# A change to a kernel

A Trainium2 kernel in raw Bass. Each change is traced through the code before it is run; then its result is given, and at the end why.

## The inputs

From the reference program:

~~~python
D_MODEL = 1024
BATCH = 1
SEQ = 1024
DEPTH = 2
N_MEM = 256
EPS = 1e-6
CHUNK = 64
CONV_W = 4
GLA_HEADS = 4
GLA_DK = 64
GLA_DV = 128
GLA_KEY = GLA_HEADS * GLA_DK
GLA_VAL = GLA_HEADS * GLA_DV
GLA_GATE_RANK = 16
GLA_GATE_NORM = 16.0
LRU_WIDTH = D_MODEL // 2
LRU_BLOCKS = 4
LRU_BLOCK = LRU_WIDTH // LRU_BLOCKS
LRU_C = 8.0
AB_IN = 2 * GLA_KEY + 2 * GLA_VAL + GLA_GATE_RANK + 2 * LRU_WIDTH
AB_MIX = GLA_VAL + LRU_WIDTH
GDN_HEADS = 8
GDN_DK = 128
GDN_DV = 128
GDN_KEY = GDN_HEADS * GDN_DK
GDN_VAL = GDN_HEADS * GDN_DV
GDN_CONV_CH = 2 * GDN_KEY + GDN_VAL
GDN_IN = GDN_CONV_CH + GDN_VAL + 2 * GDN_HEADS
XA_HEADS = 4
XA_DH = D_MODEL // XA_HEADS
D_FF = 4 * D_MODEL
N_EVEN = (DEPTH + 1) // 2
N_ODD = DEPTH // 2
kernel_name = "hybrid_gla_rglru_gdn_memxattn_block"
F32 = jnp.float32
~~~

The reference program's inputs, by name, type and shape:

~~~text
x: float32 [1, 1024, 1024]
mem: float32 [1, 256, 1024]
mix_pre_g: float32 [2, 1024]
mix_post_g: float32 [2, 1024]
ab_w_in: float32 [1, 1024, 2576]
gla_gk_w2: float32 [1, 16, 256]
gla_gk_b: float32 [1, 256]
gla_norm_g: float32 [1, 128]
lru_conv_w: float32 [1, 4, 512]
lru_conv_b: float32 [1, 512]
lru_w_a: float32 [1, 4, 128, 128]
lru_b_a: float32 [1, 512]
lru_w_x: float32 [1, 4, 128, 128]
lru_b_x: float32 [1, 512]
lru_lambda: float32 [1, 512]
ab_w_out: float32 [1, 1024, 1024]
gdn_w_in: float32 [1, 1024, 4112]
gdn_conv_w: float32 [1, 4, 3072]
gdn_a_log: float32 [1, 8]
gdn_dt_bias: float32 [1, 8]
gdn_norm_g: float32 [1, 128]
gdn_w_out: float32 [1, 1024, 1024]
xa_pre_g: float32 [2, 1024]
xa_mem_g: float32 [2, 1024]
xa_post_g: float32 [2, 1024]
xa_w_q: float32 [2, 1024, 1024]
xa_w_kv: float32 [2, 1024, 2048]
xa_w_o: float32 [2, 1024, 1024]
mlp_pre_g: float32 [2, 1024]
mlp_post_g: float32 [2, 1024]
mlp_w1: float32 [2, 1024, 4096]
mlp_w2: float32 [2, 4096, 1024]
~~~

## The kernel

This version passes the check below. Parts that the changes do not touch are left out, as marked.

~~~python
from contextlib import ExitStack
import concourse.bass as bass
from concourse import mybir
F32 = mybir.dt.float32
F32R = mybir.dt.float32r
U8 = mybir.dt.uint8
ALU = mybir.AluOpType
ACT = mybir.ActivationFunctionType
AX_X = mybir.AxisListType.X
ds = bass.ds
P = 128
D = 1024
SEQ = 1024
KT = D // P
HALF = 512
# ... lines 16 to 18 left out
LEVELS = 7
# ... lines 20 to 24 left out
GDN_H = 8
# ... lines 26 to 34 left out
class Steps:
    AHEAD = 2
    def __init__(self, sem, names):
        self.sem, self.names, self.next = sem, names.split(), 0
    def credit(self, eng):
        self.eng = eng
        eng.sem_inc(self.sem, self.AHEAD * len(self.names))
    def at(self, name, i=0):
        return (i + self.AHEAD) * len(self.names) + (self.names.index(name) + 1)
    def done(self, ins, name, i=None):
        assert self.names[self.next] == name, (self.names[self.next], name)
        self.next = (self.next + 1) % len(self.names)
        ins.then_inc(self.sem, 1)
        if i is not None:
            self.eng.wait_ge(self.sem, self.at(name, i))
class Chain:
    def __init__(self, eng, sem):
        self.eng, self.sem, self.base, self.k = eng, sem, 0, 0
# ... lines 53 to 66 left out
        self.slot, self.prev, self.nth, self.after, self.lag = [], [], [], [], []
        self.at, self.by_hand = {}, set()
        self.ring, self.last, self.held, self.count = 0, {}, {}, {}
    def unit(self, width=1):
        if width == 2:
            self.ring += self.ring % 2
        banks = tuple((self.ring + k) % 4 for k in range(width))
        self.ring += width
        self.need.append(max(self.last.get(b, -1) for b in banks))
        for b in banks:
            self.last[b] = len(self.banks)
        self.banks.append(banks)
        return len(self.banks) - 1
# ... lines 80 to 95 left out
        plan.at[name] = (len(plan.slot), len(plan.banks))
# ... lines 97 to 133 left out
def build(nc, xT, memT, wstream, lru_w, gk_w2, pvec_in, consts_in, masks_in, outT):
# ... lines 135 to 137 left out
    with ExitStack() as ctx:
        def place(name, offset, shape, dt):
            return nc.alloc_sbuf_tensor_at(name, shape, dt, offset=base + offset)
        def sem(name):
            return ctx.enter_context(nc.semaphore(name))
# ... lines 143 to 152 left out
        masks = place("masks", 124416, [P, 2 * LEVELS + 2, P], U8)
        pvec = place("pvec", 126464, [P, N_COL + 2], F32)
        small = place("small", 127520, [P, 320], F32)
        sq = place("sq", 128800, [P, HALF], F32)
        work = place("work", WORK, [P, 20, SEQ], F32)
        hid = place("hid", WORK + 8 * UNIT, [P, MLP_T, 2, SEQ], F32R)
        hidf = place("hidf", WORK + 8 * UNIT, [P, MLP_T, 2, SEQ], F32)
        memhl = place("memhl", WORK + 12 * UNIT, [P, 2, KT * N_MEM], F32R)
        ps = ctx.enter_context(nc.psum_tensor("ps", [P, 8, HALF], F32))
# ... lines 162 to 168 stand in the diff
            return flat(work[:, t:t + n, :])
        def heads(t, n=GDN_H):
            return unit(t)[:, 0:n * P].rearrange("p (h n) -> p h n", h=n)
# ... lines 172 to 177 left out
        def bank(b, n=1):
            return flat(ps[:, b:b + n, :])
        def out_of(u):
            return bank(plan.banks[u][0], len(plan.banks[u]))
        E = [slice(e * HALF, (e + 1) * HALF) for e in range(2)]
# ... lines 183 to 190 left out
        def over(ap, n):
            return ap.unsqueeze(2).to_broadcast([P, ap.shape[1], n])
        def every(ap, n):
            return ap.unsqueeze(1).to_broadcast([P, n, ap.shape[1]])
# ... lines 195 to 203 left out
        act_chain, dve_chain = sem("act_chain"), sem("dve_chain")
# ... lines 205 to 222 left out
        gprep = Steps(sem("gla_prep"), "sub")
        gpool = Steps(sem("gla_pool"), "E")
        gsel = Steps(sem("gla_select"), "m0 L0 m1 L1 m2 L2 m3 L3 S")
        gexp = Steps(sem("gla_exp"), "exp stage")
        gev = Steps(sem("gla_evac"), "tr o")
        gpe = Steps(sem("gla_pe"), "tr L0 L1 L2 L3 o s")
# ... lines 229 to 234 left out
            sem("ba_t"), sem("ba_copy"), sem("ba_sig"), sem("ba_x"), sem("ba_exp"), sem("ba_g"), sem("ba_cum"),
            sem("ba_done"))
        inv = range(LEVELS - 1)
# ... lines 238 to 248 stand in the diff
        HEADS = [(0, 0), (1, 0), (0, 1), (1, 1), (2, 0), (3, 0), (2, 1), (3, 1)]
        READY = {"mix0": 0, "out0": KT, "xq0": 2 * KT, "xo0": 4 * KT, "mlp0": 5 * KT, "mix1": 7 * KT, "xq1": 9 * KT,
# ... lines 251 to 265 left out
        gla = {
# ... lines 267 to 275 left out
            "decay": [small[:, 308 + 2 * j:310 + 2 * j].unsqueeze(2) for j in range(2)],
        }
        gs = {name: small[:, 128 + 8 * k:128 + 8 * k + n] for name, k, n in
              (("rkq", 0, 16), ("dec", 2, 8), ("gd", 3, 8), ("egl", 4, 8), ("gl", 5, 8), ("egt", 6, 8), ("g", 7, 8),
               ("ro", 8, 8), ("oss", 9, 8), ("nb", 10, 8), ("bt", 11, 8), ("beg", 12, 8), ("rqs", 13, 8), ("egs", 14, 8))}
        def halves(ap, level):
            half = CH >> (level + 1)
            v = ap.rearrange("p h (n s t) -> p h n s t", s=2, t=half)
            return v[:, :, :, 0, :], v[:, :, :, 1, :]
# ... lines 285 to 290 stand in the diff
            half = CH >> (lv + 1)
            return ap.rearrange("p h (n s t) -> p h n s t", s=2, t=half)[:, :, :, 1, :]
        def gdn_chunks(link, prepare, finish, both, per):
# ... lines 294 to 340 left out
        def _(pool):
            def gla_prepare(c, j):
# ... lines 343 to 345 left out
                for level in range(LEVELS):
                    b_lo, b_up = halves(b, level)
                    e_lo, e_up = halves(e[:, level], level)
                    ref = b_lo[:, :, :, b_lo.shape[3] - 1:b_lo.shape[3]].to_broadcast(list(b_lo.shape))
                    tt(e_lo, ref, b_lo, ALU.subtract)
                    tt(e_up, b_up, ref, ALU.subtract)
                gprep.done(tt(e[:, 7], b[:, :, CH - 1:CH].to_broadcast([P, 2, CH]), b, ALU.subtract), "sub")
# ... lines 353 to 356 left out
                for level in range(LEVELS):
# ... lines 358 to 361 left out
            def gdn(p):
                pool.wait_ge(pact.sem, pact.at("L", p))
                ppool.done(nc.gpsimd.tensor_tensor(heads(5), heads(5), over(gs["nb"], CH), ALU.mult), "L")
                pool.wait_ge(fpe.sem, fpe.at("su", p - 1))
                ppool.done(nc.gpsimd.tensor_tensor(unit(18), unit(4), unit(0), ALU.mult), "qg")
                pool.wait_ge(pact.sem, pact.at("sc", p))
                pool.wait_ge(pdve.sem, pdve.at("kn", p))
                ppool.done(nc.gpsimd.tensor_tensor(heads(17), heads(7), over(gs["dec"], P), ALU.mult), "kd")
# ... lines 370 to 384 left out
        def _(eng):
# ... lines 386 to 388 left out
            def met():
                eng.sem_inc(act_waits, 1)
            def split_hi(n, arrived=0):
# ... lines 392 to 395 left out
                A(whi[s][:], wraw[s][:], ACT.Copy).then_inc(w_hi, 1)
# ... lines 397 to 421 left out
            def epilogue(u, t, e):
# ... lines 423 to 425 left out
                A(uh(t, e), out_of(u), ACT.Copy).then_inc(evac, 1)
            def hi(b, t, e, gain, k0):
                eng.wait_ge(h_new, 16 * b + 8 * e + t + 1)
                A(ph(t, 0, e), hh(t, e), ACT.Copy, scale=col(gain, k0 + t)).then_inc(hi_ready, 1)
# ... lines 430 to 466 left out
            def mem_norm_end(layer):
                eng.wait_ge(mem_stat, layer + 1)
                link(A(small[:, 0:N_MEM], bank(7)[:, 0:N_MEM], ACT.Ln, scale=1.0 / D, bias=eps_col))
                A(small[:, 0:N_MEM], small[:, 0:N_MEM], ACT.Exp, scale=-0.5).then_inc(mem_rstd, 1)
                eng.wait_ge(mem_n, layer + 1)
                A(memhl[:, 0, :], unit(8, 2), ACT.Copy).then_inc(mem_hi, 1)
            def first_parts():
                for t in range(KT):
                    eng.wait_ge(x_tile_in[t], 16)
                    A(part(t, 0), tile(hres, t), ACT.Copy, scale=col("mix_pre_g", t)).then_inc(hi_ready, 1)
                    first_square(tile(hres, t), t)
            def mixer_out(layer):
# ... lines 479 to 489 left out
                for k in range(2 * KT):
                    splits(u + k)
                    eng.wait_ge(unit_done, u + k + 1)
                    A(kv[:, k, :], out_of(u + k)[:, 0:N_MEM], ACT.Copy).then_inc(evac, 1)
# ... lines 494 to 504 left out
            def attention(layer):
# ... lines 506 to 516 left out
                def transposed(i):
                    eng.wait_ge(xa_t, k8 + i + 1)
                    A(pt, bank(6, 2), ACT.Copy).then_inc(xa_pt, 1)
                def result(i):
# ... lines 521 to 523 left out
                    A(act[:, 2 * h:2 * h + 2, 0, E[e]], work[:, 2 * h:2 * h + 2, E[e]], ACT.Copy).then_inc(hi_ready, 1)
# ... lines 525 to 561 left out
            def hidden(u, k, h0, g=0, per=0):
# ... lines 563 to 565 left out
                A(hid[:, t, 0, E[e]], hidf[:, t, 1, E[e]], ACT.Copy).then_inc(hid_hi, 1)
# ... lines 567 to 613 left out
            def mixer0():
# ... lines 615 to 642 left out
                for t in range(LRU_T):
                    eng.wait_ge(lru_in, t + 1)
                    A(unit(t), R(t), ACT.Exp, scale=small[:, 300 + t:301 + t])
                    A(R(t), R(t), ACT.Tanh, scale=small[:, 304 + t:305 + t]).then_inc(lru_decay, 1)
# ... lines 647 to 653 left out
                for t in range(GLA_H):
                    splits(ub + 4 + t)
                    eng.wait_ge(evac, ub + 4 + t + 1)
# ... lines 657 to 662 stand in the diff
                    eng.wait_ge(gpe.sem, gpe.at("L3", c - 2))
                    eng.wait_ge(gprep.sem, gprep.at("sub", c))
                    eng.wait_ge(gsel.sem, gsel.at("S", c - 2))
# ... lines 666 to 670 left out
                    met()
                    A(vs, work[:, 8:12, ds(c * CH, CH)], ACT.Copy)
                    A(gla["QS"][j], work[:, 4:6, ds(c * CH, CH)], ACT.Copy)
                    gexp.done(A(ks, work[:, 6:8, ds(c * CH, CH)], ACT.Copy), "stage", c)
                def finish(c, j):
                    eng.wait_ge(gpe.sem, gpe.at("tr", c))
                    A(gla["ktok"], bank(5)[:, 0:2 * P].rearrange("p (h n) -> p h n", h=2), ACT.Copy)
                    gev.done(A(gla["vtok"], bank(4).rearrange("p (h n) -> p h n", h=4), ACT.Copy), "tr", c)
                    eng.wait_ge(gpe.sem, gpe.at("o", c))
                    met()
                    gev.done(A(work[:, 8:12, ds(c * CH, CH)], bank(6).rearrange("p (h n) -> p h n", h=4), ACT.Copy),
# ... lines 682 to 685 left out
                eng.wait_ge(gsel.sem, gsel.at("S", NCH - 1))
# ... lines 687 to 697 left out
                for h in range(GLA_H):
                    eng.wait_ge(o_n, h + 1)
                    A(part(LRU_T + h, 0), unit(8 + h), ACT.Copy).then_inc(hi_ready, 1)
                split_hi(plan.at["out0"][0] + 3)
                eng.wait_ge(act_ready, 2 * KT)
            def mixer1():
# ... lines 704 to 739 left out
                beta = small[:, 64:128].rearrange("p (c h) -> p c h", c=NCH)
                ba = unit(9)[:, 0:128].rearrange("p (c k) -> p c k", c=NCH)
                A(beta, ba[:, :, 0:GDN_H], ACT.Sigmoid).then_inc(ba_sig, 1)
# ... lines 743 to 748 left out
                link.loop(GDN_H - 3, 0, lambda i: body(2, i))
                count["split"] += 4 * (GDN_H - 4)
                body(7)
                def in_dram(kind):
                    done = 16 + 32 * GDN_H
                    eng.wait_ge(stored[kind in (1, 2)], done - 16 if kind in (0, 1) else done)
                def load(kind, c):
                    eng.dma_start(heads(kind), qkvz[kind, :, :, ds(c * CH, CH)].rearrange("h p n -> p h n")) \
                        .then_inc(loaded[kind], 16)
                def loads(p):
                    eng.wait_ge(pdve.sem, pdve.at("at", p - 1))
# ... lines 760 to 762 left out
                def squares(p):
                    eng.wait_ge(ppe.sem, ppe.at(f"x{LEVELS - 2}1", p - 1))
                    eng.wait_ge(pdve.sem, pdve.at("dg", p))
                    eng.wait_ge(loaded[1], 16 * p + 16)
                    pact.done(A(unit(7), unit(1), ACT.Square), "sqk", p)
                    eng.wait_ge(loaded[0], 16 * p + 16)
                    pact.done(A(unit(14), unit(0), ACT.Square), "sqq", p)
                    eng.wait_ge(ppe.sem, ppe.at("nrm", p))
                    link(A(gs["rkq"], bank(4)[:, 0:16], ACT.Ln, bias=eps_col))
                    pact.done(A(gs["rkq"], gs["rkq"], ACT.Exp, scale=-0.5), "rk", p)
                def new_values(c):
                    eng.wait_ge(fpe.sem, fpe.at("vn", c))
                    fact.done(A(unit(16), bank(6, 2), ACT.Copy), "vn", c)
                def decays(p):
                    eng.wait_ge(pdve.sem, pdve.at("m", p))
                    pact.done(A(unit(4), bank(0, 2), ACT.Exp), "eg", p)
                    pact.done(A(unit(5), unit(5), ACT.Exp), "L", p)
                    pact.done(A(unit(6), unit(6), ACT.Exp, scale=-1.0), "LT", p)
                    A(gs["dec"], gs["gd"], ACT.Exp)
                    A(gs["egl"], gs["gl"], ACT.Exp)
                    pact.done(A(gs["egt"], gs["g"], ACT.Exp), "sc", p)
                    eng.wait_ge(ppe.sem, ppe.at("knt", p))
                    pact.done(A(unit(8), bank(2, 2), ACT.Copy), "knt", p)
                def output_squares(c):
                    eng.wait_ge(fdve.sem, fdve.at("o1", c))
                    eng.wait_ge(fpe.sem, fpe.at("su", c))
                    fact.done(A(unit(16), unit(19), ACT.Square), "osq", c)
                def output_rms(c):
# ... lines 791 to 799 stand in the diff
                        ms = slice(2 * g, 2 * g + 2)
                        eng.wait_ge(ppe.sem, ppe.at(f"q{n}{g}", p))
                        if last:
                            copy = A(Qt[:, ms, :], bank(2 * g)[:, 128 * g:128 * g + 128]
                                     .rearrange("p (m n) -> p m n", m=2), ACT.Copy)
                        else:
                            copy = A(Qc[:, :, ms, :], ps[:, 2 * g:2 * g + 2, 64 * g:64 * g + 64]
                                     .rearrange("p t (m n) -> p t m n", m=2), ACT.Copy)
                        pact.done(copy, f"q{n}{g}", p)
                        eng.wait_ge(ppe.sem, ppe.at(f"t{n}{g}", p))
                        pact.done(A(Xc[:, ms, :], bank(4 + g)[:, 256 * g:256 * g + 256]
                                    .rearrange("p (m n) -> p m n", m=2), ACT.Copy), f"t{n}{g}", p)
                    if last:
                        for r, at in T64:
                            copy = A(heads(13)[r, :, at], Zc[r], ACT.Copy)
                        pact.done(copy, "zd", p)
                def result_hi(c):
                    eng.wait_ge(fdve.sem, fdve.at("res", c))
                    met()
                    fact.done(A(act[:, :, 0, ds(c * CH, CH)], heads(19), ACT.Copy), "hi", c)
                def prepare(p):
                    for kind in (1, 0, 2):
                        in_dram(kind)
# ... lines 823 to 829 stand in the diff
                            loads(p + 1)
                    in_dram(3)
                def both(c, more):
                    load(3, c)
                    squares(c + 1)
# ... lines 835 to 841 stand in the diff
                            output_rms(c)
                            if more:
                                loads(c + 2)
# ... lines 845 to 849 left out
                def finish(c):
                    load(3, c)
                    new_values(c)
                    output_squares(c)
# ... lines 854 to 859 stand in the diff
            for t in range(KT):
                eng.dma_start(hres[:, t, :], xT[:, t, :]).then_inc(x_tile_in[t], 16)
            eng.dma_start(unit(10), lru_w).then_inc(lruw_in, 16)
            eng.dma_start(small[0:16, 0:256], gk_w2).then_inc(lruw_in, 16)
            eng.dma_start(unit(14, 2), masks_in.rearrange("p m n -> p (m n)")).then_inc(mask_in, 16)
            eng.wait_ge(const_in, 32)
            eng.wait_ge(cols_set, 2)
# ... lines 867 to 872 stand in the diff
            mixer0()
            for layer in range(2):
                if layer:
# ... lines 876 to 880 left out
        def _(eng):
            V = nc.vector
            TT, TS, STT = V.tensor_tensor, V.tensor_scalar, V.scalar_tensor_tensor
            link = Chain(eng, dve_chain)
            count = {"sq": 0, "adds": 0, "normed": 0, "split": 0}
            def met():
                eng.sem_inc(dve_waits, 1)
# ... lines 888 to 935 left out
            def first_lo():
                link(V.memset(unit(SSQ), 0.0))
# ... lines 938 to 956 left out
            def log1p(e, out, s, s2):
                link(TS(s, e, 2.0, None, ALU.add))
                link(V.reciprocal(s, s))
# ... lines 960 to 1023 left out
            def attention(layer):
# ... lines 1025 to 1047 left out
                def output(i):
                    h, e = HEADS[i]
                    eng.wait_ge(xa_v, k8 + i + 1)
                    V.tensor_copy(work[:, 2 * h:2 * h + 2, E[e]], ps[:, 6:8, :]).then_inc(xa_o, 1)
# ... lines 1052 to 1119 left out
            def mlp(layer):
# ... lines 1121 to 1132 left out
                def total(u, k, g=0, per=0, first=False):
                    t, e = k % 8, k // 8
                    eng.wait_ge(unit_done, per * g + (u + 8 + k + 1))
                    if first:
                        V.tensor_copy(uh(t, e), out_of(u + 8 + k)).then_inc(evac, 1)
# ... lines 1138 to 1207 left out
            def decay_rates():
# ... lines 1209 to 1214 left out
                TS(small[:, 304:308], small[:, 288:292], LRU_C, None, ALU.mult).then_inc(lru_lam, 1)
            def mixer0():
# ... lines 1217 to 1238 left out
                def gla_gate(hp):
# ... lines 1240 to 1245 left out
                    def scan(c):
                        b = gk[:, ds(c * CH, CH)]
                        V.tensor_tensor_scan(b, ones, b, 0.0, ALU.mult, ALU.add).then_inc(gk_cum, 1)
# ... lines 1249 to 1283 left out
                def finish(c, j):
# ... lines 1285 to 1291 left out
                    for pair in range(4):
                        eng.wait_ge(gpe.sem, gpe.at(f"L{pair}", c))
                        met()
                        for lv in range(2):
                            mask = masks[:, 2 * pair + lv, :].unsqueeze(1).unsqueeze(1).to_broadcast([P, 2, 2, CH])
                            data = ps[:, 2 * (pair % 2):2 * (pair % 2) + 2, lv * W2:(lv + 1) * W2] \
                                .rearrange("p a (b n) -> p a b n", b=2)
                            gsel.done(V.copy_predicated(at4, mask, data), f"L{pair}" if lv else f"m{pair}", c)
                            if not lv:
                                met()
                    eng.wait_ge(gpe.sem, gpe.at("s", c))
                    eng.wait_ge(gsel.sem, gsel.at("S", c - 1))
# ... lines 1304 to 1311 left out
                for t in range(LRU_T):
                    V.tensor_copy(part(t, 0), unit(t)).then_inc(hi_ready, 1)
# ... lines 1314 to 1326 left out
            def mixer1():
# ... lines 1328 to 1373 left out
                V.tensor_copy(grid(0, 16), heads_of(bank(4, 2))[:, :, 0:16]).then_inc(ba_copy, 1)
                eng.wait_ge(ba_copy, 1)
                dt = pvec[:, COL["gdn_dt_bias"]:COL["gdn_dt_bias"] + 8]
                TT(grid(128), grid(0, 16)[:, :, 8:16], every(dt, NCH), ALU.add).then_inc(ba_x, 1)
# ... lines 1378 to 1382 left out
                link(TT(grid(320), grid(320), every(grids[:, 256:264], NCH), ALU.mult))
                TS(grids[:, 512:576], grids[:, 320:384], -1.0, None, ALU.mult).then_inc(ba_g, 1)
                link.loop(GDN_H - 3, 9, lambda i: body(2, i))
                count["split"] += 4 * (GDN_H - 4)
                body(7)
                eng.wait_ge(silu_done, 3 * GDN_H + 3)
                eng.wait_ge(ba_cum, 1)
# ... lines 1390 to 1401 stand in the diff
                    V.tensor_copy(gs["egs"], gs["egl"])
                    TS(gs["rqs"], gs["rkq"][:, 8:16], float(P) ** -0.5, None, ALU.mult)
                    V.tensor_copy(gs["g"], small[:, ds(p * GDN_H, GDN_H)])
                    link(V.tensor_copy(gs["bt"], small[:, ds(p * GDN_H + 64, GDN_H)]))
                    TS(gs["nb"], gs["bt"], -1.0, None, ALU.mult)
                    pdve.done(TT(g, every(ident, GDN_H), over(gs["g"], CH), ALU.mult), "dg", p)
                def rhs(c):
                    on_pe(fpe, "ks", c)
                    link(TT(heads(19), heads_of(bank(6, 2)), over(gs["beg"], P), ALU.mult))
                    fdve.done(TT(unit(9), unit(9), unit(19), ALU.subtract), "r", c)
                def differences(p):
                    on_pe(ppe, "grow", p)
                    grow = heads_of(bank(0, 2))
                    V.tensor_copy(gs["gl"], grow[:, :, CH - 1:CH].rearrange("p h o -> p (h o)"))
# ... lines 1416 to 1418 left out
                    pdve.done(TS(unit(6), unit(4), 0.0, None, ALU.max), "m", p)
                def keys(p):
                    on_pe(ppe, "kt", p)
                    on_act(pact, "rk", p)
                    pdve.done(TT(heads(7), heads_of(bank(2, 2)), over(gs["rkq"][:, 0:8], P), ALU.mult), "kn", p)
                def values_(p):
                    on_pe(ppe, "vt", p)
                    pdve.done(TT(heads(9), heads_of(bank(4, 2)), over(gs["bt"], P), ALU.mult), "vb", p)
                def output_state(c, su_bank=0):
                    on_pe(fpe, "o", c)
                    fdve.done(TT(heads(19), heads_of(bank(6, 2)), over(gs["rqs"], P), ALU.mult), "o1", c)
                    link(TT(S, S, over(gs["egs"], P), ALU.mult))
# ... lines 1431 to 1439 stand in the diff
                    link(TT(LT, LT, every(masks[:, CAUSAL, :], GDN_H), ALU.mult))
                def output_squares(c):
                    on_act(fact, "osq", c)
                    fdve.done(V.tensor_reduce(gs["oss"], heads(16), AX_X, ALU.add), "ss", c)
                def matrix(p):
                    on_pool(ppool, "L", p)
# ... lines 1446 to 1455 stand in the diff
                def output_scaled(c):
                    on_act(fact, "ro", c)
                    fdve.done(TT(heads(19), heads(19), over(gs["ro"], P), ALU.mult), "o2", c)
                def level(p, n):
                    lv = LEVELS - 2 - n
                    w = 32 if lv else 64
                    for k in range(2):
                        on_pe(ppe, f"x{n}{k}", p)
                        met()
                        for o in range(2):
                            hs = slice(4 * k + o, 4 * k + 4, 2)
                            data = bank(2 * k + o)[:, 2 * w * k:2 * w * k + 2 * w]
                            if lv:
                                new = upper(Zc[:, hs, :], lv)
                                at = (lv - 1) % 2 * 64
                                mask = upper(masks[:, COMPACT + (lv - 1) // 2, at:at + 64].unsqueeze(1), lv) \
                                    .to_broadcast(list(new.shape))
                                copy = V.copy_predicated(new, mask, data.rearrange("p (m n t) -> p m n t", m=2,
                                                                                   t=new.shape[3]))
                            else:
                                copy = V.tensor_copy(Z[0:64, hs, 64:P],
                                                     data[0:64].rearrange("p (m n) -> p m n", m=2))
                        pdve.done(copy, f"z{n}{k}")
                def result(c, ot_bank=6):
                    on_pe(fpe, "ot", c)
# ... lines 1481 to 1483 left out
                def result_lo(c):
                    on_act(fact, "hi", c)
                    fdve.done(TT(act[:, :, 1, ds(c * CH, CH)], heads(19), act[:, :, 0, ds(c * CH, CH)].bitcast(F32),
                                 ALU.subtract), "lo", c)
                def prepare(p):
                    start(p)
                    identity(p)
                    differences(p)
# ... lines 1492 to 1497 stand in the diff
                        level(p, n)
                def both(c, more):
                    p = c + 1
# ... lines 1501 to 1503 left out
                    differences(p)
                    keys(p)
                    values_(p)
# ... lines 1507 to 1512 stand in the diff
                        level(p, n)
                        if n == 0:
                            output_scaled(c)
# ... lines 1516 to 1522 left out
                def finish(c):
                    link(V.tensor_copy(gs["egs"], gs["egl"]))
# ... lines 1525 to 1532 left out
                for name in ("egl", "rkq"):
                    link(V.memset(gs[name], 0.0))
                gdn_chunks(link, prepare, finish, both, 6)
            for s in (gsel, pdve, fdve):
# ... lines 1537 to 1542 left out
            link(V.tensor_copy(masks[:], unit(14, 2).rearrange("p (m n) -> p m n", n=P)))
# ... lines 1544 to 1552 left out
        def _(eng):
            mm, tr = nc.tensor.matmul, nc.tensor.transpose
            link = Chain(eng, None)
            def met():
                eng.sem_inc(pe_waits, 1)
# ... lines 1558 to 1563 left out
            def units(pairs, e, rhs=of_act, kts=KT, first=0, width=HALF, ready=None, after=None, i=0, di=0):
                for kt in range(kts):
                    if ready:
                        eng.wait_ge(*ready(kt))
                    for n, u in pairs:
# ... lines 1569 to 1573 left out
                        for hl, xp in ((0, 0), (0, 1), (1, 0)):
                            last = mm(out_of(u)[:, 0:width], (wlo if hl else whi)[s][:, at:at + P], rhs(kt, xp, e),
# ... lines 1576 to 1580 left out
            def both_halves(n, u, i=0):
# ... lines 1582 to 1585 left out
                for kt in range(KT):
                    for hl, xp in ((0, 0), (0, 1), (1, 0)):
                        for e in range(2):
                            last = mm(out_of(u)[:, E[e]], (wlo if hl else whi)[s][:, kt * P:(kt + 1) * P],
                                      act[:, kt, xp, E[e]], start=kt == hl == xp == 0, stop=kt == KT - 1 and hl == 1)
                last.then_inc(unit_done, 1)
            def first_pair(n, u):
                eng.wait_ge(w_split, n + 2)
                for kt in range(KT):
                    eng.wait_ge(act_ready, kt + 1)
                    for j in range(2):
                        for hl, xp in ((0, 0), (0, 1), (1, 0)):
                            for e in range(2):
                                last = mm(out_of(u + j)[:, E[e]],
# ... lines 1600 to 1604 left out
            def first_stat():
                eng.wait_ge(first_used, KT)
                for e in range(2):
                    last = mm(bank(4 + e), ones, uh(SSQ, e), start=True, stop=True)
                last.then_inc(stat_done, 1)
            def stat(b, which):
                e = int(which in (POST_B, PRE_B))
                eng.wait_ge(sq_used, added(b, which))
                mm(bank(4 + e), ones, uh(SSQ, e), start=True, stop=True).then_inc(stat_done, 1)
            def mem_stat_(layer):
                eng.wait_ge(mem_ssq, layer + 1)
                mm(bank(7)[:, 0:N_MEM], ones, small[:, 0:N_MEM], start=True, stop=True).then_inc(mem_stat, 1)
# ... lines 1617 to 1761 left out
            def mixer0():
# ... lines 1763 to 1768 left out
                for t in range(LRU_T):
                    eng.wait_ge(lru_conv, t + 1)
                    for k in range(2):
# ... lines 1772 to 1774 left out
                        for half in range(2):
                            at = slice(half * HALF, (half + 1) * HALF)
                            last = mm(out_of(u)[:, at], w, unit(t)[:, at], start=True, stop=True)
                        last.then_inc(unit_done, 1)
                for hp in range(2):
                    u = ua + 9 + 2 * LRU_T + hp
                    eng.wait_ge(evac, plan.need[u] + 1)
                    for half in range(2):
                        at = slice(half * HALF, (half + 1) * HALF)
                        last = mm(out_of(u)[:, at], small[0:16, hp * P:(hp + 1) * P], unit(11)[0:16, at], start=True,
# ... lines 1785 to 1789 left out
                def chunk(c, j):
# ... lines 1791 to 1796 left out
                    for pair in range(4):
                        if pair < 2:
                            eng.wait_ge(gsel.sem, gsel.at(f"L{pair + 2}", c - 1))
                        else:
                            eng.wait_ge(gsel.sem, gsel.at(f"L{pair - 2}", c))
                        for lv in range(2):
                            level = 2 * pair + lv
                            for h in range(GLA_H):
                                par, hp = h % 2, h // 2
                                rows = slice(64 * par, 64 * par + 64)
                                lhs = e[rows, level, hp, :] if level < DIAG else ks[rows, hp, :]
                                rhs = e[rows, level, hp, :] if level < DIAG else q[rows, hp, :]
                                at = lv * W2 + hp * CH
                                last = mm(ps[:, 2 * (pair % 2) + par, at:at + CH], lhs, rhs, start=True, stop=True)
                        gpe.done(last, f"L{pair}")
                    eng.wait_ge(gev.sem, gev.at("tr", c))
                    eng.wait_ge(gsel.sem, gsel.at("S", c - 1))
                    eng.wait_ge(gsel.sem, gsel.at("L3", c))
                    for h in range(GLA_H):
                        par, hp = h % 2, h // 2
                        o = bank(6)[:, h * CH:(h + 1) * CH]
                        mm(o, gla["S"][:, hp, :], gla["QZ"][j][:, h, :], start=True, stop=False)
                        last = mm(o, gla["vtok"][:, h, :], gla["AT"][:, 2 * par + hp, :], start=False, stop=True)
                    gpe.done(last, "o")
                    for h in range(GLA_H):
                        par, hp = h % 2, h // 2
                        last = mm(ps[64 * par:64 * par + 64, 7, hp * P:(hp + 1) * P],
# ... lines 1824 to 1830 left out
                eng.wait_ge(gsel.sem, gsel.at("S", NCH - 1))
                for h in range(GLA_H):
# ... lines 1833 to 1835 left out
                    for half in range(2):
                        at = slice(half * HALF, (half + 1) * HALF)
                        last = mm(bank(4 + 2 * (h % 2), 2)[:, at], ones, unit(4 + h)[:, at], start=True, stop=True)
                    last.then_inc(o_stat, 1)
            def mixer1():
# ... lines 1841 to 1845 left out
                transposes(heads_of(bank(4, 2)), heads(7), NCH).then_inc(ba_t, 1)
# ... lines 1847 to 1849 left out
                mm(bank(6)[:, 0:64], tri, unit(9)[:, 512:576], start=True, stop=True).then_inc(ba_cum, 1)
# ... lines 1851 to 1853 left out
                link.loop(GDN_H - 3, 0, head)
                def on(steps, name, i):
                    eng.wait_ge(steps.sem, steps.at(name, i))
                def each(first_bank, lhs, rhs, hs=range(GDN_H), start=True, stop=True):
                    for h in hs:
                        last = mm(bank(first_bank + (h // 4 - hs[0] // 4))[:, (h % 4) * P:(h % 4 + 1) * P],
# ... lines 1860 to 1866 stand in the diff
                        last = mm(bank(k), ones, unit(4)[:, k * HALF:(k + 1) * HALF], start=True, stop=True)
                    ppe.done(last, "grow")
                    eng.wait_ge(loaded[1], 16 * p + 16)
                    ppe.done(transposes(heads_of(bank(2, 2)), heads(1), GDN_H), "kt")
                    on(pact, "sqq", p)
                    for k, t in enumerate((7, 14)):
                        for h in range(GDN_H):
                            last = mm(bank(4)[:, 8 * k + h:8 * k + h + 1], heads(t)[:, h, :], ones[:, 0:1], start=True,
                                      stop=True)
                    ppe.done(last, "nrm")
                def state_keys(c):
                    on(fdve, "s", c - 1)
                    on(pdve, f"z{LEVELS - 2}1", c)
                    fpe.done(each(6, KNT, S), "ks")
                def new_values(c):
                    on(fdve, "r", c)
                    on(pact, "zd", c)
                    fpe.done(each(6, Z, R), "vn")
                def keys_values(p):
                    on(pdve, "kn", p)
                    ppe.done(transposes(heads_of(bank(2, 2)), KN, GDN_H), "knt")
                    eng.wait_ge(loaded[2], 16 * p + 16)
                    on(pact, "rk", p)
                    ppe.done(transposes(heads_of(bank(4, 2)), heads(2), GDN_H), "vt")
                def output_state(c, su_bank=0):
                    on(fact, "vn", c)
                    on(ppool, "kd", c)
                    for h in range(GDN_H):
                        o = bank(6 + h // 4)[:, (h % 4) * P:(h % 4 + 1) * P]
                        mm(o, QG[:, h, :], S[:, h, :], start=True, stop=False)
                        last = mm(o, AT[:, h, :], VN[:, h, :], start=False, stop=True)
                    fpe.done(last, "o")
                    if not su_bank:
                        on(pact, "eg", c + 1)
                    fpe.done(each(su_bank, KD, VN), "su")
                def matrices(p, c):
                    on(pact, "knt", p)
                    if c is not None:
                        on(fdve, "o1", c)
# ... lines 1906 to 1916 stand in the diff
                    fpe.done(transposes(heads_of(bank(ot_bank, 2)), heads(19), GDN_H), "ot")
                def products(n, k):
                    lv = LEVELS - 2 - n
                    for m in (2 * k, 2 * k + 1):
                        for t, (r, at) in enumerate(T64):
                            for o, (ro, _) in enumerate(T64):
                                if lv:
                                    last = mm(bank(2 * k + t)[ro, 32 * m:32 * m + 32], M[r, 2 * m + o, at],
                                              upper(Zc[r, 2 * m + o:2 * m + o + 1, :], lv)[:, 0], start=True, stop=True)
                                elif t:
                                    last = mm(bank(2 * k)[ro, 64 * m:64 * m + 64], M[r, 2 * m + o, 0:64], Zc[r, 2 * m + o, :],
                                              start=True, stop=True)
                    return last
                def updates(n, k):
                    lv = LEVELS - 2 - n
                    for m in (2 * k, 2 * k + 1):
                        for t, (r, at) in enumerate(T64):
                            for o, (ro, _) in enumerate(T64):
                                if lv:
                                    last = mm(bank(2 * k + o)[r, 32 * m:32 * m + 32], Xc[ro, m, at], Qc[ro, t, m, :],
                                              start=True, stop=True)
                                elif not t:
                                    last = mm(bank(2 * k + o)[r, 64 * m:64 * m + 64], Xc[ro, m, at], Qt[ro, m, :],
                                              start=True, stop=True)
                    return last
                def inverse(p, between=None):
                    for n in inv:
                        if n == 2 and between:
                            between()
                        for k in range(2):
# ... lines 1947 to 1953 stand in the diff
                                on(pdve, "at", p)
                            for m in (2 * k, 2 * k + 1):
                                last = tr(bank(4 + k)[:, P * m:P * m + P], flat(Zc[:, 2 * m:2 * m + 2, :]), ident)
                            ppe.done(last, f"t{n}{k}")
                        for k in range(2):
                            on(pact, f"t{n}{k}", p)
                            met()
                            ppe.done(updates(n, k), f"x{n}{k}")
# ... lines 1962 to 1989 left out
            for s in (gpe, ppe, fpe):
# ... lines 1991 to 1999 left out
def host_arrays(x):
# ... lines 2001 to 2014 left out
    for layer in range(2):
        if layer:
            w = x["gdn_w_in"][0]
            for h in range(GDN_H):
                if h == 1:
                    stream += blocks(w[:, 4 * GDN_H * P:])
                for kind in range(4):
                    at = kind * GDN_H * P + h * P
# ... lines 2023 to 2041 left out
    for level in range(LEVELS):
# ... lines 2043 to 2045 left out
    own = 64 * (tok[:, None] // 64) + np.arange(64)[None, :]
    compact = [np.take_along_axis(m, own, 1) for m in levels[1:]]
    compact = [np.concatenate(compact[k:k + 2], axis=1) for k in range(0, 6, 2)]
    compact += [np.zeros((P, P), bool)] * (LEVELS - 1 - len(compact))
    masks = np.stack(levels + [np.eye(P, dtype=bool)] + compact + [levels[-1].T, tok[:, None] <= tok[None, :]], axis=1)
# ... lines 2051 to 2068 left out
~~~

## The check

Each version is built for the chip and then run in the instruction-level simulator with its race detector on. The run must end, and the outputs must be finite and agree with the reference within bounds. A version can fail by a data race, a semaphore race, a deadlock, NaN or inf, wrong values, a read of memory that it has not written, or a refusal by the build. The simulator fills memory that was never written with NaN and refuses most reads of bytes that still belong to an earlier tile.

## Change 1, to the kernel above

~~~diff
--- before.py
+++ after.py
@@ -162,7 +162,7 @@
         qkvz = nc.dram_tensor("qkvz", [4, GDN_H, P, SEQ], F32, kind="Internal").ap()
         ident, ones, tri = consts[:, 0:P], consts[:, P:2 * P], consts[:, 2 * P:3 * P]
         one_col, eps_col = pvec[:, N_COL:N_COL + 1], pvec[:, N_COL + 1:N_COL + 2]
-        DIAG, COMPACT, PAIRS, CAUSAL = LEVELS, LEVELS + 1, 2 * LEVELS, 2 * LEVELS + 1
+        DIAG, COMPACT, CAUSAL = LEVELS, LEVELS + 1, 2 * LEVELS + 1
         def flat(ap):
             return ap.rearrange("p a n -> p (a n)")
         def unit(t, n=1):
@@ -238,11 +238,11 @@
         ppe = Steps(sem("gdn_prep_pe"), "grow kt nrm knt vt g qk z " +
                     " ".join(f"q{n}0 t{n}0 q{n}1 t{n}1 x{n}0 x{n}1" for n in inv))
         fpe = Steps(sem("gdn_fin_pe"), "ks vn o su ot")
-        pact = Steps(sem("gdn_prep_act"), "sqk sqq rk eg L LT sc knt z " +
+        pact = Steps(sem("gdn_prep_act"), "sqk sqq rk eg L LT sc knt " +
                      " ".join(f"q{n}0 t{n}0 q{n}1 t{n}1" for n in inv) + " zd")
         fact = Steps(sem("gdn_fin_act"), "vn osq ro hi")
         ppool = Steps(sem("gdn_prep_pool"), "L qg kd")
-        pdve = Steps(sem("gdn_prep_dve"), "dg m kn vb mn x0 beg at " +
+        pdve = Steps(sem("gdn_prep_dve"), "dg m kn vb mn z beg at " +
                      " ".join(f"z{n}{k}" for n in inv for k in range(2)))
         fdve = Steps(sem("gdn_fin_dve"), "r o1 s ss o2 res lo")
         out_done = sem("out_done")
@@ -285,6 +285,7 @@
         T64 = [(slice(64 * t, 64 * t + 64), slice(64 * t, 64 * t + 64)) for t in range(2)]
         Xc = unit(12)[:, 0:HALF].rearrange("p (m n) -> p m n", m=GDN_H // 2)
         Zc = unit(12)[:, HALF:SEQ].rearrange("p (h n) -> p h n", h=GDN_H)
+        own = small[:, 248:312]
         Qc = unit(14)[:, 0:256].rearrange("p (t m n) -> p t m n", t=2, m=GDN_H // 2)
         Qt = unit(14)[:, 0:256].rearrange("p (m n) -> p m n", m=GDN_H // 2)
         def upper(ap, lv):
@@ -657,6 +658,7 @@
                     A(unit(12 + t), unit(12 + t), ACT.Silu).then_inc(gate_ready, 1)
                 splits(ub + 8)
                 splits(ub + 9)
+                nc.scalar.preload_act_table_set("natural_log_exp_and_others")
                 eng.wait_ge(lru_y, LRU_T)
                 def prepare(c, j):
                     e, vs, ks = gla["E"][j], gla["VS"][j], gla["KS"][j]
@@ -791,9 +793,6 @@
                     eng.wait_ge(fdve.sem, fdve.at("ss", c))
                     link(A(gs["ro"], gs["oss"], ACT.Ln, scale=1.0 / P, bias=eps_col))
                     fact.done(A(gs["ro"], gs["ro"], ACT.Exp, scale=-0.5), "ro", c)
-                def first_z(p):
-                    eng.wait_ge(ppe.sem, ppe.at("z", p))
-                    pact.done(A(Zc, bank(0).rearrange("p (h n) -> p h n", h=GDN_H), ACT.Copy), "z", p)
                 def level(p, n):
                     last = n == LEVELS - 2
                     for g in range(2):
@@ -823,7 +822,6 @@
                         load(kind, p)
                     squares(p)
                     decays(p)
-                    first_z(p)
                     for n in inv:
                         level(p, n)
                         if n == 0:
@@ -835,7 +833,6 @@
                     new_values(c)
                     decays(c + 1)
                     output_squares(c)
-                    first_z(c + 1)
                     for n in inv:
                         level(c + 1, n)
                         if n == 0:
@@ -854,6 +851,7 @@
                     output_rms(c)
                     result_hi(c)
                     split_hi(plan.at["out1"][0] + 3)
+                nc.scalar.preload_act_table_set("natural_log_exp_and_others")
                 gdn_chunks(link, prepare, finish, both, 2)
             for s in (gexp, gev, pact, fact):
                 s.credit(eng)
@@ -867,6 +865,7 @@
             for n in range(3):
                 split_hi(n)
             first_parts()
+            nc.scalar.preload_act_table_set("natural_log_exp_and_others")
             link(A(small[:, 284:288], pvec[:, COL["lru_lambda"]:COL["lru_lambda"] + 4], ACT.Abs))
             A(small[:, 284:288], small[:, 284:288], ACT.Exp, scale=-1.0).then_inc(lam_exp, 1)
             first_rstd()
@@ -1390,12 +1389,14 @@
                 link(V.tensor_copy(small[:, 0:64], bank(6)[:, 0:64]))
                 link(V.memset(unit(15), 0.0))
                 link(V.memset(unit(13), 0.0))
+                for r, at in T64:
+                    copy = V.tensor_copy(own[r], ident[r, at])
+                link(copy)
                 eng.wait_ge(ba_sig, 2)
                 def on_pe(steps, name, i):
                     eng.wait_ge(steps.sem, steps.at(name, i))
                 on_act = on_pool = on_pe
                 g, L, LT, S = heads(4), heads(5), heads(6), heads(15)
-                Y = unit(12)[:, 0:HALF].rearrange("p (h n) -> p h n", h=GDN_H)
                 Z = heads(13)
                 def start(p):
                     on_pool(ppool, "kd", p - 1)
@@ -1431,9 +1432,8 @@
                     on_pe(fpe, "su", c)
                     fdve.done(TT(unit(15), unit(15), bank(su_bank, 2), ALU.add), "s", c)
                 def identity(p):
-                    for r, at in T64:
-                        copy = V.tensor_copy(Y[r], ident[r, at].unsqueeze(1).to_broadcast([64, GDN_H, 64]))
-                    link(copy)
+                    on_act(pact, "zd", p - 1)
+                    link(V.tensor_copy(Zc, every(own, GDN_H)))
                 def decayed(p):
                     on_act(pact, "sc", p)
                     pdve.done(TT(gs["beg"], gs["bt"], gs["egt"], ALU.mult), "beg", p)
@@ -1446,10 +1446,13 @@
                     on_pe(ppe, "g", p)
                     pdve.done(TT(unit(10), bank(6, 2), unit(5), ALU.mult), "mn", p)
                     met()
-                    for r, at in T64:
-                        pairs = masks[r, PAIRS, at].unsqueeze(1).to_broadcast([64, GDN_H, 64])
-                        copy = V.copy_predicated(Y[r], pairs, heads(10)[r, :, at])
-                    pdve.done(copy, "x0", p)
+                def seed(p):
+                    on_pe(ppe, "z", p)
+                    met()
+                    at = (LEVELS - 2) % 2 * 64
+                    pairs = masks[:, COMPACT + (LEVELS - 2) // 2, at:at + 64]
+                    pdve.done(V.copy_predicated(Zc, every(pairs, GDN_H),
+                                                bank(0).rearrange("p (h n) -> p h n", h=GDN_H)), "z", p)
                 def scores(p):
                     on_pe(ppe, "qk", p)
                     pdve.done(TT(unit(11), bank(4, 2), unit(6), ALU.mult), "at", p)
@@ -1492,6 +1495,7 @@
                     keys(p)
                     values_(p)
                     matrix(p)
+                    seed(p)
                     decayed(p)
                     scores(p)
                     for n in inv:
@@ -1507,6 +1511,7 @@
                     output_state(c)
                     matrix(p)
                     output_squares(c)
+                    seed(p)
                     decayed(p)
                     scores(p)
                     for n in inv:
@@ -1860,7 +1865,6 @@
                                   lhs[:, h, :], rhs[:, h, :], start=start, stop=stop)
                     return last
                 KN, KNT, R, M, AT, Z, S, VN, KD, QG = (heads(t) for t in (7, 8, 9, 10, 11, 13, 15, 16, 17, 18))
-                Y = unit(12)[:, 0:HALF].rearrange("p (h n) -> p h n", h=GDN_H)
                 def start(p):
                     on(pdve, "dg", p)
                     for k in range(2):
@@ -1906,11 +1910,11 @@
                     ppe.done(each(6, KNT, KNT), "g")
                     on(pdve, "vb", p)
                     ppe.done(each(4, KNT, heads(0)), "qk")
-                    on(pdve, "x0", p)
+                    on(pdve, "mn", p)
                     met()
                     for h in range(GDN_H):
                         for r, at in T64:
-                            last = mm(bank(0)[r, 64 * h:64 * h + 64], Y[r, h, :], ident[r, at], start=True, stop=True)
+                            last = mm(bank(0)[r, 64 * h:64 * h + 64], M[r, h, at], ident[r, at], start=True, stop=True)
                     ppe.done(last, "z")
                 def output_transposes(c, ot_bank=6):
                     on(fdve, "o2", c)
@@ -1947,7 +1951,7 @@
                             if n:
                                 on(pdve, f"z{n - 1}{k}", p)
                             elif k == 0:
-                                on(pact, "z", p)
+                                on(pdve, "z", p)
                             met()
                             ppe.done(products(n, k), f"q{n}{k}")
                             if n == 0 and k == 0:
~~~

### Trace

1. Hunks in order.
- `PAIRS` is dropped. `masks` keeps its shape.
- `pact` loses step `z`, and `pdve` renames `x0` to `z` in the same place.
- New `own = small[:, 248:312]`, 64 F32 columns.
- Three `preload_act_table_set("natural_log_exp_and_others")` calls on ScalarE.
- `first_z` (ScalarE, bank 0 to `Zc`) and both its calls go.
- DVE setup fills `own`. Both views `Y` go.
- `identity` writes all of `Zc` after waiting for `pact` `zd`.
- `seed` waits for `ppe` `z`, then predicates bank 0 into `Zc`. It is called in `prepare` and `both`.
- PE `z` transposes blocks of `M` instead of `Y`, gated by `mn`. The first products wait for `pdve` `z`.

2. Step names. The `done` assertion needs program order to match the list. DVE `prepare` gives dg (`start`), m, kn, vb, mn, z (`seed`), beg, at, then z00 and on, which matches `"dg m kn vb mn z beg at "`. In `both`, `matrix`, `output_squares` (`fdve` only), `seed`, `decayed` keep that order. ScalarE gives sqk sqq rk eg L LT sc knt q00 t00 and so on to zd, without z, which also matches. `names.index("z")` compares whole list entries, so z00 does not clash. Credits and `at` both use `len(names)`, so the shorter `pact` stays consistent. Nothing printed still waits for `pact` `z` or `pdve` `x0`.

3. Chain counts. `gdn_chunks(..., 6)` on DVE counts links per trip. The old `identity` linked once, and the new one links once. The new `link(copy)` for `own` stands before the loop. ScalarE's removed `first_z` used no link, so its 2 holds.

4. Does the first `identity` wait block? For p = 0 the target is `at("zd", -1)` = 1·len + len = 2·len, since zd is the last name. That equals the credit `AHEAD * len(names)`. For p = 1 the target is 3·len, reached by ScalarE's zd of chunk 0. That copy follows t51 on ScalarE and needs nothing from DVE's next chunk. For p = 15 the target is 17·len, in the same way. There is no cycle here. The call of `identity` in `both` lies in lines left out; its old counterpart had to run each chunk too.

5. Who still reads `Zc` of chunk p-1 when `identity(p)` overwrites it? PE reads it in `products` and in the `t{n}{k}` transposes; `updates` reads `Xc`, `Qc` and `Qt`. The last such read is t51. ScalarE waits for t51 before its copy, then copies `Zc` into `heads(13)` as zd. PE completes in program order by the Trainium skill's page on TensorE, so q50, t50 and q51 are done as well. `on_act(pact, "zd", p - 1)` therefore covers the PE reads and ScalarE's own. Of zd's two copies only the second carries the count, but ScalarE is strict FIFO.

6. First-chunk occupants of unit 12. Old `Y` was written in the lower half by the same `identity`; now the upper half is. Earlier users of the unit in mixer1 are in left-out lines, so nothing can be shown there. DVE has passed `silu_done` and `ba_cum` by that point, and the printed code shows no separate use of the upper half.

7. Bank 0 on PE. Could the new gate `mn` be too early for writing it? Earlier readers of bank 0 are DVE `differences`, ScalarE eg, and in `both` DVE `output_state` reading su.
- DVE: the m read and the s read precede mn in the same queue, a strict FIFO, and both calls stand before `matrix(p)`.
- ScalarE: mn follows `on_pool(ppool, "L", p)`, Pool's L waits for `pact` L, and that follows eg.
So every reader is finished at mn. PE reads `M`, which is exactly what mn wrote, so the read has its producer's count.

8. Bank 0 afterwards. DVE `seed` reads it after `on_pe(ppe, "z", p)`. The next PE writer is `products(0, 0)` into banks 0 and 1, after `on(pdve, "z", p)`. ScalarE's next read of bank 0 is q00, which follows those products. No two engines share the bank at once. For k = 1, banks 2 and 3 hold the knt transposes; PE has already waited for `pact` knt in `matrices`, so removing `pact` z opens nothing there.

9. Deadlock through `seed`. PE z needs vb and mn, both earlier on DVE than `seed`. PE does not need beg or at until t00. In `both`, `output_squares(c)` stands before `seed` and waits for osq; ScalarE runs that after o1 and su, and DVE has passed both in `output_state`. ScalarE's first level waits for q00, which waits for `pdve` z, which needs only ScalarE steps that stand before that first level. The graph closes without a cycle.

10. Is the value right? Old: `Y = I + pairs(M)` with `levels[-1].T`, then transposed. New: `mm` with lhsT `M[r, h, at]` and the identity gives the transposed block, masked untransposed. The index is `COMPACT + 5 // 2` = 8 + 2 = 10 and the column start is 5 % 2 · 64 = 64. On the host, `compact` holds levels[1..6] in pairs, so entry 2 is levels 5 and 6, and the second half is level 6 = `levels[-1]`, with each row's own 64 columns. It is the expected mask. The full `M` blocks already feed `products`, so the wider transpose meets no new kind of value, and unmasked elements are not copied.

11. Diagonal. `own[r]` takes `ident[r, at]` for rows 0–63 with columns 0–63 and rows 64–127 with columns 64–127: a [P, 64] array with the local diagonal. `every(own, GDN_H)` is [P, 8, 64], the shape of `Zc`. Its first copy is unlinked, but the second is linked and DVE is in order. Identity to seed is a write after a write on DVE, and the `link` separates them. Levels write `Zc` again only after x00, which depends on `pdve` z.

12. Is `small[:, 248:312]` free? The highest `gs` entry is egs at 128 + 112 = 240 to 247. The cum and beta blocks use 0–127. The LRU columns 284–307 and GLA `decay` 308–311 belong to mixer0, which feeds mixer1 through the layers between. `mem_norm_end` writes 0–255, which would also destroy live `gs`, so it cannot overlap this loop. The tile ends at 320. Users in left-out lines cannot be checked.

13. Operand rules. `copy_predicated` has one SBUF mask (U8) and one PSUM F32 source, as in the GLA selects: one PSUM tensor input, all starting at partition 0. PE z keeps row and column positions 0 and 64, into disjoint quadrants. The extra `met()` adds one to `dve_waits` per chunk; no printed wait uses it.

14. The table preloads. The set has both exp and ln by the Trainium skill's page on ScalarE, and Abs and Copy are filler in every set. Square in the GDN loop was already there before the change. No semaphore or buffer is touched. How the builder treats the call is not printed, which leaves some residue.

15. Weighing. No fault was found in order, count, mask or space. The riskiest new access is DVE's early overwrite of `Zc` in `identity`; `on_act(pact, "zd", p - 1)` closes it. Remaining doubt sits in the preload call and in unseen users of `small` and unit 12. The forecast is a pass.

Verdict before the run: it passes the check (chance of passing: 86 in 100).

### Result

The version passed the check. It also gave the right result on a Trainium2 chip.

## Why change 1 passed

A near version failed with a data race:

~~~text
RaceCondition: Single-core race (core 0)
WRITE(work_69) without proper synchronization with prior op READ(work_69) which is Activation instruction #821, but this WRITE is only synchronized with Activation instructions through #820.
Prior Instruction I-2621 : ACT Activation wait:S[gdn_prep_act]>=98 out=[dt.float32@work_69_set+13312:[[20480, 64], [128, 8], [1, 64]]] in=[dt.float32@work_69_set+12800:[[20480, 64], [1, 512]], 0, 1, 0] func=ActivationFunctionType.Copy 
Current Instruction I-6000 : DVE TensorCopy wait:S[gdn_prep_dve]>=R[DVE_tmp_5997] out=[dt.float32@work_69_set+12800:[[20480, 128], [1, 512]]] in=[dt.float32@small_67_set+248:[[320, 128], [0, 8], [1, 64]]]  update:S[dve_chain]++1
~~~

From that version to this one:

~~~diff
--- before.py
+++ after.py
@@ -1433,4 +1433,5 @@
                     fdve.done(TT(unit(15), unit(15), bank(su_bank, 2), ALU.add), "s", c)
                 def identity(p):
+                    on_act(pact, "zd", p - 1)
                     link(V.tensor_copy(Zc, every(own, GDN_H)))
                 def decayed(p):
@@ -1448,4 +1449,5 @@
                 def seed(p):
                     on_pe(ppe, "z", p)
+                    met()
                     at = (LEVELS - 2) % 2 * 64
                     pairs = masks[:, COMPACT + (LEVELS - 2) // 2, at:at + 64]
~~~

The place most easily broken is `identity(p)`. Its DVE copy now overwrites all of `Zc`, which ScalarE's "zd" copies of chunk p-1 read on the way to `heads(13)`. Before the change, `first_z` refilled `Zc` on ScalarE's own queue behind those copies, and DVE's `identity` wrote only `Y`, in the other half of the unit.

`on_act(pact, "zd", p - 1)` now orders the two engines. The near version lacks it. Its message names the pair: I-2621, ScalarE's read at offset 12800 (12·1024 + 512, `Zc`) into 13312 (unit 13), and I-6000, DVE's write of `Zc` from `small` column 248.

`pact` has 33 names and a credit of 66, so I-2621's wait for 98 is chunk 0's t51, and "zd" would be 99. DVE reached t51 only through PE's x51. That is likely why the message says "only synchronized with Activation instructions through #820".

The near version also lacks `met()` in `seed`; the message does not name it, and the effect of each line alone was not run.

The rule, from the code and the message: a cross-engine overwrite needs a wait from which the completion of the reader's last read follows, on the reader's own count or through other engines that waited for it. The Trainium skill's overview page agrees that engines synchronise only through semaphores.

The trace in hindsight. The forecast was right. Step 5 decided it: it asked who still reads `Zc` and closed on the "zd" wait, the line whose absence raced. Step 4's count for chunk 0 recomputes: 2·len equals the credit.

One detail of step 4 is false: there is no p = 15. The loop reads `small[:, ds(p * GDN_H, GDN_H)]` from a block of 64 columns with eight heads, and a chunk is 128 tokens wide, so p runs from 0 to 7 and the last target is 9·len. The formula and the conclusion of the step are not touched by it. Step 6 (earlier users of unit 12), step 4 (the call of `identity` in `both`) and step 12 (other users of `small`) rested partly on left-out lines, and step 14 on a guess about the preload call. The pass settles these doubts for this build and its simulated run, and the chip gave the right result as well.

To carry over. When the write of a reused buffer moves from the engine that last read it to another engine, check that the new writer waits on the count of that last read, or on a step that itself follows that count, and not only on an earlier step of the reader reached through a third engine.
